# A change to a kernel

A Trainium2 kernel in raw Bass. Each change is traced through the code before it is run; then its result is given, and at the end why.

## The inputs

From the reference program:

~~~python
D_MODEL = 1024
BATCH = 1
SEQ = 1024
DEPTH = 1
DEC_BATCH = 8
DEC_SEQ = 4
PAST_LEN = 512
PAGE_SIZE = 128
N_BRANCH = 4
BRANCH_W = D_MODEL // 4
H_A = 4
HD_A = BRANCH_W // H_A
Q_BLOCK = 128
SB_BIAS_INIT = -8.0
H_B = 4
DK_B = BRANCH_W // H_B
DV_B = BRANCH_W // H_B
CHUNK_B = 64
W_C = BRANCH_W
H_C = 4
CONV_C = 4
RG_C = 8.0
W_D = BRANCH_W
POOL_WINDOWS = (2, 4, 8, 16)
POOL_G = len(POOL_WINDOWS)
POOL_HIST = max(POOL_WINDOWS) - 1
D_FF = 2816
CONV_F = 3
D_PLE = 256
EPS = 1e-6
IN_SIZES = (BRANCH_W,) * 10 + (N_BRANCH * D_MODEL,)
F32 = jnp.float32
kernel_name = 'hybrid_sb_hgrn2_rglru_pool_decoder_step'
~~~

The reference program's inputs, by name, type and shape:

~~~text
x_prompt: float32 [1, 1024, 1024]
x_sample: float32 [8, 4, 1024]
cache_k: float32 [1, 40, 128, 4, 64]
cache_v: float32 [1, 40, 128, 4, 64]
state_hgrn: float32 [1, 8, 4, 64, 64]
state_rglru_h: float32 [1, 8, 256]
state_rglru_conv: float32 [1, 8, 3, 256]
state_pool: float32 [1, 8, 15, 256]
state_ffn_conv: float32 [1, 8, 2, 5632]
page_table: int32 [8, 4]
p_prompt: float32 [1, 1, 1024, 256]
p_sample: float32 [1, 8, 4, 256]
norm_mix: float32 [1, 1024]
w_in: float32 [1, 1024, 6656]
q_norm: float32 [1, 64]
k_norm: float32 [1, 64]
sb_bias: float32 [1, 4]
lb_logits: float32 [1, 256]
hgrn_norm: float32 [1, 64]
conv_c_w: float32 [1, 4, 256]
conv_c_b: float32 [1, 256]
w_rg_a: float32 [1, 4, 64, 64]
b_rg_a: float32 [1, 256]
w_rg_x: float32 [1, 4, 64, 64]
b_rg_x: float32 [1, 256]
lam: float32 [1, 256]
w_pool: float32 [1, 4, 64, 64]
pool_scale: float32 [1, 256]
w_branch: float32 [1, 4, 256, 1024]
w_out: float32 [1, 1024, 1024]
norm_ffn: float32 [1, 1024]
w_up: float32 [1, 1024, 5632]
conv_f_w: float32 [1, 3, 5632]
conv_f_b: float32 [1, 5632]
w_down: float32 [1, 2816, 1024]
norm_ple: float32 [1, 1024]
w_ple_gate: float32 [1, 1024, 1024]
w_ple: float32 [1, 256, 1024]
~~~

## The kernel

This version passes the check below. Parts that the changes do not touch are left out, as marked.

~~~python
from contextlib import ExitStack
import numpy as np
import concourse.bass as bass
from concourse import mybir
F32 = mybir.dt.float32
F32R = mybir.dt.float32r
I32 = mybir.dt.int32
ALU = mybir.AluOpType
ACT = mybir.ActivationFunctionType
ds = bass.ds
P = 128
D = 1024
SEQ = 1024
DB, DL = 8, 4
NS = DB * DL
T = SEQ + NS
KD = D // P
HW = D // 4
HD = 64
# ... lines 20 to 24 left out
DPLE = 256
KP = DPLE // P
# ... lines 27 to 29 left out
SPANS = ((0, 512), (512, 512), (1024, NS))
HIST = 15
EXT = HIST + SEQ + DB * (HIST + DL)
# ... lines 33 to 38 stand in the diff
    at, n = {}, 0
    for name, width in entries:
        at[name] = n
        n += width
    return at, n
PAR, NPAR = table(("norm_mix", KD), ("norm_ffn", KD), ("norm_ple", KD), ("conv_c_w", 8), ("conv_c_b", 2),
                  ("b_rg_a", 2), ("b_rg_x", 2), ("lam", 2), ("pool_scale", 2), ("q_norm", 1), ("k_norm", 1),
                  ("hgrn_norm", 1), ("sb_head", NH), ("sb_row", 1))
CON, NCON = table(("ident", P), ("mean", P), ("headmean", P), ("bd", P), ("strict", P), ("notstrict", P),
                  ("newkeys", NS), ("notnewkeys", NS), ("invw", 2), ("corr", 2 * HIST), ("batch", DB))
NR = 23500
EARLY = 3
# ... lines 51 to 56 stand in the diff
          ("norms", 1), ("normed", 2), ("steps", 8), ("samples", 7))
def parts(place):
    first = 0
    for name, n in PLACES:
        if name == place:
            return range(first, first + n)
        first += n
    assert False, place
assert sum(n for _, n in PLACES) == 3 * UNITS
class Link:
# ... lines 67 to 69 left out
        for ins in inss:
# ... lines 71 to 73 left out
    def rounds(self, times, body):
        first = self.n
        body(0)
        per = self.n - first
        with self.eng.Fori(1, times) as i:
            self.base, self.n = i * per, first
            body(i)
            assert self.n == first + per
        self.base, self.n = 0, first + times * per
# ... lines 83 to 86 left out
def wait_prior(eng, sem, value):
    if not isinstance(value, int) or value > 0:
        eng.wait_ge(sem, value)
def program(nc, a, o):
    with ExitStack() as ctx:
        def sb(name, shape, dt=F32):
            return ctx.enter_context(nc.sbuf_tensor(name, shape, dt))
        sems = {}
        def S(name):
            if name not in sems:
                sems[name] = ctx.enter_context(nc.semaphore(name))
            return sems[name]
# ... lines 99 to 101 left out
        smasks = sb("smasks", [NS, 3, NS], I32)
# ... lines 103 to 105 left out
        H = sb("H", [P, KD, T])
# ... lines 107 to 110 left out
        Z = BIG[:, 0:16 * T].rearrange("p (c t) -> p c t", c=16)
        R0 = 16 * T
        ps = [ctx.enter_context(nc.psum_tensor(f"ps{s}", [P, 1536], F32)) for s in range(2)]
        pst = [ctx.enter_context(nc.psum_tensor(f"pst{s}", [P, 512], F32)) for s in range(2)]
# ... lines 115 to 119 left out
        def pc(name, j=0, n=1):
            return par[:, PAR[name] + j:PAR[name] + j + n]
# ... lines 122 to 154 left out
        xin = Z[:, 8:16, :]
# ... lines 156 to 161 left out
        atts = r.take(2, NS)
# ... lines 163 to 187 left out
        MIX = r.take(KD, T)
# ... lines 189 to 193 left out
        Uh = rounded("Uh", r.at, 2, KD, P)
        Ul = rounded("Ul", r.at + 2 * KD * P, 2, KD, P)
        ACC = Region(r.at - R0 + 4 * KD * P).take(T)
        Hh, Hl = rounded("Hh", -8 * T, KD, T), rounded("Hl", 0, KD, T)
        Ht = rounded("Ht", r.at - 2 * KD * P - 2 * T, 2, T)
        SPLIT = (0, 1, 6, 7, 2, 3, 4, 5)
        X = Z[:, 0:KD, :]
# ... lines 201 to 203 left out
        Ml = rounded("Ml", R0, KD, T)
        Fl = rounded("Fl", 8 * T, KD, T)
        Gh, Gl = rounded("Gh", R0, 2, T), rounded("Gl", R0 + 2 * T, 2, T)
        Dh, Dl = rounded("Dh", R0 + 4 * T, 2, KD, P), rounded("Dl", R0 + 4 * T + 2 * KD * P, 2, KD, P)
        assert 4 * T + 4 * KD * P <= at
        draw = Region(at).take(2, KD, P)
# ... lines 210 to 215 stand in the diff
        @block.sync
        def _(sp):
# ... lines 218 to 224 stand in the diff
            sp.dma_start(wrg, a["wrg"]).then_inc(S("cd_in"), 16)
            sp.dma_start(wpool, a["wpool"]).then_inc(S("cd_in"), 16)
            sp.dma_start(chist, a["chist"]).then_inc(S("cd_in"), 16)
# ... lines 228 to 239 left out
            def out(name, src, idx=None):
                nonlocal outs
                dst = o[name] if idx is None else o[name][idx]
                sp.dma_start(dst, src).then_inc(S("stored"), 16)
# ... lines 244 to 258 left out
            out("v_s", VT[0:NS, NCH, 0:HW])
# ... lines 260 to 293 left out
            def late_weights(i, v):
                src = a["wgl"][i, v] if isinstance(i, int) else a["wgl"][ds(i, 1), v].rearrange("o p k m -> (o p) k m")
                sp.dma_start(uraw[:, v % 2], src).then_inc(S(f"mg_in{v % 2}"), 16)
            def branch_weights(i, q):
                src = a["wb"][q] if isinstance(i, int) else \
                    a["wb"][ds(i * 2 + q, 1)].rearrange("o p n k m -> (o p) n k m")
                sp.dma_start(mwb[:, q], src).then_inc(S(("mw_in", "mb_in")[q]), 16)
# ... lines 301 to 321 left out
            sp.wait_ge(S("m_gate"), 4 * LATE)
            for q in range(2):
                sp.dma_start(X[:, q, :], a["x"][q]).then_inc(S(f"x_in{q}"), 16)
            def tiles(r, src):
                for half in range(2):
                    if isinstance(r, int) and r == 0:
# ... lines 328 to 330 left out
                    sp.dma_start(uraw[:, half], src(half)).then_inc(S(f"uw_in{half}"), 16)
            def outer(name, i, half):
                x = a[name]
                return x[i * 2 + half] if isinstance(i, int) else x[ds(i * 2 + half, 1)].rearrange("o p k m -> (o p) k m")
            def up_weights(c):
                tiles(c + UP, lambda half: a["wu"][c, :, half] if isinstance(c, int) else
                      a["wu"][ds(c, 1), :, half].rearrange("o p k m -> (o p) k m"))
            tiles(0, lambda half: outer("wo", 0, half))
# ... lines 339 to 345 stand in the diff
            up_weights(1)
            sp.wait_ge(S("n2_h"), 8)
            sp.dma_start(draw, a["wd"][0]).then_inc(S("d_in"), 16)
# ... lines 349 to 354 left out
                tiles(i + PLE, lambda half: outer("wpg", i, half))
            gate_weights(0)
            sp.wait_ge(S("d_lo"), NF // 2)
# ... lines 358 to 364 stand in the diff
            sp.wait_ge(S("stored"), outs)
            sp.wait_ge(S("y_out0"), 64)
            sp.wait_ge(S("y_out1"), 64)
        @block.tensor
        def _(pe):
            def dense(out, w, rhs, kk, first=True, last=True):
                ins = None
                for k in range(kk):
                    for t0, n in SPANS:
                        ins = nc.tensor.matmul(out[:, t0:t0 + n], w[:, k], rhs[:, k, t0:t0 + n],
                                               start=first and k == 0, stop=last and k == kk - 1)
                return ins
            def whole(out, w, rhs):
                ins = None
                for t0, n in SPANS:
                    ins = nc.tensor.matmul(out[:, t0:t0 + n], w, rhs[:, t0:t0 + n], start=True, stop=True)
                return ins
            def gate(p, halves=(0, 1)):
# ... lines 383 to 388 left out
                for k in range(4 * halves[0], 4 * halves[-1] + 4):
                    ins = nc.tensor.matmul(gbank, gw[:, u % 2, k], H[:, k, part * PART:part * PART + PART],
# ... lines 391 to 393 left out
            def dense3(out, w, x, kk, ready=None):
                for k in range(kk):
# ... lines 396 to 403 stand in the diff
                if k == KD - 2:
                    ins.then_inc(S("n1_read"), 1)
                    pe.wait_ge(S("con_in"), 16)
                    pe.wait_ge(S("n1_ss"), 8)
                    for g, (t0, n) in enumerate(SPANS):
                        if g == 2:
                            pe.wait_ge(S("n1_ln"), 1)
                        nc.tensor.matmul(pst[g % 2][:, 0:n], cc("mean"), SS[:, t0:t0 + n], start=True, stop=True)\
                            .then_inc(S("norm_sum"), 1)
                pe.wait_ge(S("n1_x"), k + 1)
                for s in range(2):
                    if k == 0:
                        pe.wait_ge(S(f"zw_in{s}"), 16)
                    ins = dense(ps[s], zw[:, s, k:k + 1], H[:, k:k + 1], 1, k == 0, k == KD - 1)
                    if k == KD - 1:
                        ins.then_inc(S(f"z_done{s}"), 1)
            def z_round(i):
                for s in range(2):
                    pe.wait_ge(S(f"zw_in{s}"), i * 16 + 16)
                    wait_prior(pe, S(f"z_free{s}"), i)
                    for k in range(KD):
                        if isinstance(i, int) and s == 0:
                            pe.wait_ge(S("n1_h"), k + 1)
                        ins = dense(ps[s], zw[:, s, k:k + 1], H[:, k:k + 1], 1, k == 0, k == KD - 1)
# ... lines 428 to 431 left out
            def unit(u, w, x, ready):
# ... lines 433 to 435 left out
                elif u >= 4:
                    pe.wait_ge(S("vt_free"), u - 3)
                whole(ps[u % 2], w, x).then_inc(S("cd_done"), 1)
            def tokens(t):
                n = P if t < NCH else NS
# ... lines 441 to 444 left out
                for k in range(KD):
                    ins = nc.tensor.matmul(ps[t % 2][0:n, 0:512], H[:, k, t * P:t * P + n], wvi[:, k, :],
# ... lines 447 to 462 left out
            for i in range(2):
# ... lines 464 to 518 left out
                for g in range(4):
                    bank = ps[g // 2][:, (g % 2) * 512:(g % 2) * 512 + 512]
                    first = True
                    for hh in range(2):
                        for c in (2 * g, 2 * g + 1):
                            dst = bank[:, (2 * hh + c % 2) * P:(2 * hh + c % 2) * P + P]
                            if c:
                                nc.tensor.matmul(dst, Sall[:, c, :], QE[:, c * P:c * P + P], start=first,
                                                 stop=False, skip_group_check=True)
                                first = False
                            ins = nc.tensor.matmul(dst, VT[:, c, HW + i * P:HW + i * P + P], att[:, c, hh, :],
                                                   start=first, stop=True, skip_group_check=True)
                            first = False
                ins.then_inc(S("b_odone"), 1)
                pe.wait_ge(S("s0_in"), 16)
                first = True
                for hh in range(2):
                    for b in range(DB):
# ... lines 537 to 539 left out
                        first = False
# ... lines 541 to 615 left out
            for i in range(2):
                ins = nc.tensor.matmul(ps[0][:, PAST:PAST + NS], QSall[:, i, :], Z[:, KA + i, SEQ:T],
# ... lines 618 to 620 left out
            for j in range(PAGES):
                ins = nc.tensor.transpose(pst[0][:, j * P:j * P + P], beta[:, 0, j * P:j * P + P], cc("ident"))
            ins = nc.tensor.transpose(pst[1][0:NS, 0:P], beta[:, 0, PAST:PAST + NS], cc("ident"))
            ins.then_inc(S("a_tdone"), 1)
            pe.wait_ge(S("a_tfree"), tgroups[32] + 2)
            for i in range(2):
                nc.tensor.matmul(ps[1][:, i * P:i * P + P], VT[0:NS, NCH, i * P:i * P + P], wT[0:NS, 1, 0:P],
# ... lines 628 to 637 left out
            def m_round(i):
                for u in range(8):
# ... lines 640 to 644 left out
                    if u >= EARLY:
                        v = u - EARLY
                        pe.wait_ge(S("m_lo"), i * LATE + (v + 1))
                        if v == 0:
                            if isinstance(i, int):
                                pe.wait_ge(S("h_lo"), KD)
                                pe.wait_ge(S("h_hi"), KD)
# ... lines 652 to 658 stand in the diff
                        wait_prior(pe, S("m_pfree"), i * 8 + (u - 1))
                    if u >= EARLY or u == 1:
                        wait_prior(pe, S("m_pfree"), i * 8 + (u if u > 1 else 0))
# ... lines 662 to 664 left out
            pe.wait_ge(S("m_sig"), 32)
            def o_round(i):
                for q in range(2):
# ... lines 668 to 674 stand in the diff
            whole(ps[0], cc("mean"), nSS).then_inc(S("norm_sum"), 1)
            pe.wait_ge(S("norm_rs"), 2)
# ... lines 677 to 688 stand in the diff
                    for half in range(2):
                        pe.wait_ge(S("u_lo"), i * 4 + (2 * UP + 2 * q + half + 1))
                        if q == 0:
                            wait_prior(pe, S(f"u_free{half}"), i * 2)
# ... lines 693 to 700 stand in the diff
            rounds(pe, 11, u_round)
            down(10)
            pe.wait_ge(S("r_ss"), 16)
            whole(ps[0], cc("mean"), dSS).then_inc(S("norm_sum"), 1)
            pe.wait_ge(S("norm_rs"), 3)
            pe.wait_ge(S("g_ready"), NF + 1)
            def embedding(i, q):
# ... lines 708 to 714 stand in the diff
                    if first and q == 0:
                        embedding(i, q)
# ... lines 717 to 723 stand in the diff
            rounds(pe, 4, p_round)
        @block.scalar
        def _(act):
            link = Link(act, S("act_chain"))
            def rstd(src, dst):
                link(nc.scalar.activation(dst, src, ACT.Ln, bias=epsc))
                return nc.scalar.activation(dst, dst, ACT.Exp, scale=-0.5)
# ... lines 731 to 743 stand in the diff
                nc.scalar.activation(RS[:, t0:t0 + n], pst[g % 2][:, 0:n], ACT.Ln, bias=epsc).then_inc(S("n1_ln"), 1)
            act.wait_ge(S("n1_ln"), 3)
            nc.scalar.activation(RS, RS, ACT.Exp, scale=-0.5).then_inc(S("norm_rs"), 1)
            act.wait_ge(S("c_abs"), 1)
            nc.scalar.activation(small[:, 4:6], small[:, 2:4], ACT.Exp, scale=-1.0).then_inc(S("c_exp"), 1)
            def z_round(i):
                for s in range(2):
                    act.wait_ge(S(f"z_done{s}"), i + 1)
                    ins = nc.scalar.activation(Z[:, ds(i * 2 + s, 1), :] if not isinstance(i, int) else Z[:, i * 2 + s:i * 2 + s + 1, :],
                                               ps[s][:, 0:T].rearrange("p (o t) -> p o t", o=1), ACT.Copy)
# ... lines 754 to 756 left out
            for i in range(2):
                act.wait_ge(S("cd_done"), 2 * i + 1)
                nc.scalar.activation(cR[:, i], ps[0][:, 0:T], ACT.Sigmoid, bias=pc("b_rg_a", i)).then_inc(S("cd_free"), 1)
                act.wait_ge(S("cd_done"), 2 * i + 2)
                ins = nc.scalar.activation(cI[:, i], ps[1][:, 0:T], ACT.Sigmoid, bias=pc("b_rg_x", i))
                ins.then_inc(S("cd_free"), 1)
            def tokens(t):
                n = P if t < NCH else NS
                act.wait_ge(S("vt_done"), t + 1)
                nc.scalar.activation(VT[0:n, t, :], ps[t % 2][0:n, 0:512], ACT.Copy).then_inc(S("vt_free"), 1)
# ... lines 767 to 769 left out
            for i in range(2):
                act.wait_ge(S("cd_done"), 5 + i)
                nc.scalar.activation(Z[:, XD + i, :], ps[i][:, 0:T], ACT.Copy, scale=pc("pool_scale", i))\
# ... lines 773 to 775 left out
            for i in range(2):
                if i:
                    act.wait_ge(S("c_scanned"), 1)
                link(nc.scalar.activation(cA, cR[:, i], ACT.Exp, scale=small[:, 20 + i:21 + i]))
                nc.scalar.activation(cB, cA, ACT.Square).then_inc(S("c_a"), 1)
                nc.scalar.activation(cR[:, i], cR[:, i], ACT.Tanh, scale=small[:, 22 + i:23 + i]).then_inc(S("c_a"), 1)
# ... lines 782 to 788 left out
            def gate_out(p):
# ... lines 790 to 792 left out
                nc.scalar.activation(gstage[:, p % 2], gbank, ACT.Copy).then_inc(S("gate_out"), 1)
# ... lines 794 to 796 left out
            link(nc.scalar.activation(tA, tA, ACT.Exp, scale=-1.0))
            nc.scalar.activation(tA, tA, ACT.Ln, bias=1.0).then_inc(S("b_act_pre"), 1)
            act.wait_ge(S("b_dve_pre"), 1)
            nc.scalar.activation(f2, f2, ACT.Sigmoid, scale=-1.0).then_inc(S("b_act_pre"), 1)
# ... lines 801 to 807 left out
            for i in range(2):
# ... lines 809 to 817 left out
                nc.scalar.activation(bE, bd_, ACT.Exp, scale=-1.0).then_inc(S("b_kexp"), 1)
                gate_out(parts(f"start{i}")[-2 if i == 0 else 0])
                for g in range(3):
# ... lines 821 to 823 left out
                    nc.scalar.activation(kdt[0:m, 4 * g:4 * g + w // P, :].rearrange("p c m -> p (c m)"),
                                         pst[(3 * i + g) % 2][0:m, 0:w], ACT.Copy).then_inc(S("b_tfree"), 1)
# ... lines 826 to 828 left out
                for l, m in enumerate(LEVELS):
# ... lines 830 to 837 left out
                    nc.scalar.activation(kv[:, :, 0, :], dv[:, :, 0, :], ACT.Exp, scale=-1.0).then_inc(S("b_exps"), 1)
# ... lines 839 to 870 left out
            def sticks(n):
# ... lines 872 to 876 left out
                nc.scalar.activation(keep[:, n % 2, 0:w], ps[n % 2][:, 0:w], ACT.Sigmoid,
                                     scale=-HD ** -0.5, bias=negb[:, h:h + 1]).then_inc(S("a_stick"), 1)
                nc.scalar.activation(beta[:, n % 2, 0:w], ps[n % 2][:, 0:w], ACT.Sigmoid,
                                     scale=HD ** -0.5, bias=pc("sb_head", h)).then_inc(S("a_scfree"), 1)
# ... lines 881 to 901 left out
            nc.scalar.activation(keep[:, 0, 0:PAST + NS], ps[0][:, 0:PAST + NS], ACT.Sigmoid,
                                 scale=-HD ** -0.5, bias=negb[:, 4:5]).then_inc(S("as_stick"), 1)
            nc.scalar.activation(beta[:, 0, 0:PAST + NS], ps[0][:, 0:PAST + NS], ACT.Sigmoid,
                                 scale=HD ** -0.5, bias=pc("sb_row")).then_inc(S("as_stick"), 1)
            def split_high(j):
                if j < KD:
                    if j >= 2:
                        act.wait_ge(S("h_lo"), j - 1)
                    nc.scalar.activation(Ht[:, j % 2], H[:, SPLIT[j]], ACT.Copy).then_inc(S("h_t"), 1)
                if j >= 1:
                    act.wait_ge(S("h_lo"), j)
                    nc.scalar.activation(Hh[:, SPLIT[j - 1]], H[:, SPLIT[j - 1]], ACT.Copy).then_inc(S("h_hi"), 1)
# ... lines 914 to 917 left out
            nc.scalar.activation(wT[:, 0, 0:PAST], pst[0][:, 0:PAST], ACT.Copy).then_inc(S("a_tfree"), 1)
            nc.scalar.activation(wT[0:NS, 1, 0:P], pst[1][0:NS, 0:P], ACT.Copy).then_inc(S("a_tfree"), 1)
            for j in range(2, KD + 1):
                split_high(j)
            def late_high(i, v):
                act.wait_ge(S(f"mg_in{v % 2}"), i * (16 * (3 - v % 2)) + 16 * (v // 2 + 1))
                nc.scalar.activation(Uh[:, v % 2], uraw[:, v % 2], ACT.Copy).then_inc(S("m_hi"), 1)
            def m_round(i, last=False):
                for u in range(8):
                    if u < EARLY:
                        act.wait_ge(S("mw_in"), i * 32 + 32)
                    else:
                        act.wait_ge(S("m_gate"), i * LATE + (u - EARLY + 1))
# ... lines 931 to 944 left out
            def tile_high(r, half):
                act.wait_ge(S(f"uw_in{half}"), r * 16 + 16)
                nc.scalar.activation(Uh[:, half], uraw[:, half], ACT.Copy).then_inc(S("u_hi"), 1)
            for half in range(2):
                tile_high(0, half)
            for k in range(KD):
                act.wait_ge(S("mix_ready"), k + 1)
                nc.scalar.activation(Hh[:, k], MIX[:, k], ACT.Copy).then_inc(S("h_hi"), 1)
            def o_squares(i):
                for q in range(2):
# ... lines 955 to 957 left out
                    src = X[:, i * 2 + q:i * 2 + q + 1, :] if isinstance(i, int) else X[:, ds(i * 2 + q, 1), :]
                    wait_prior(act, S("r_ss"), i * 2 + q)
                    nc.scalar.activation(nSQ.rearrange("p (o t) -> p o t", o=1), src, ACT.Square)\
# ... lines 961 to 965 left out
            for k in range(KD):
                act.wait_ge(S("split_raw"), k + 1)
                nc.scalar.activation(Hh[:, k], ntmp[:, k % 2], ACT.Copy).then_inc(S("split_hi"), 1)
            act.wait_ge(S("tables_in"), 64)
            def u_round(i, last=False):
                def at(x, q):
                    c = i * 2 + q
                    return x[:, c:c + 1] if isinstance(i, int) else x[:, ds(c, 1)]
                for q in range(2):
                    for half in range(2):
                        act.wait_ge(S(f"u_done{half}"), i * 2 + (q + 1))
                        if half == 0:
                            if q or not isinstance(i, int) or i:
                                act.wait_ge(S("g_ready"), i * 2 + q)
                            fp = small[:, 64:72]
                            link(nc.scalar.activation(fp.rearrange("p (o e) -> p o e", o=1), at(fpar, q), ACT.Copy))
                        src = ps[half][:, 0:T]
                        nc.scalar.activation(V[:, half], src, ACT.Identity, scale=fp[:, 4 * half + 2:4 * half + 3],
                                             bias=fp[:, 4 * half + 3:4 * half + 4]).then_inc(S("u_tap"), 1)
                        fo = at(FO, q)[:, :, half, :]
                        nc.scalar.activation(fo[:, :, 0:2], src[:, SEQ - 2:SEQ].rearrange("p (o e) -> p o e", o=1),
                                             ACT.Copy).then_inc(S(f"u_read{half}"), 1)
                        nc.scalar.activation(
                            fo[:, :, 2:18].rearrange("p o (b e) -> p (o b) e", b=DB),
                            src[:, SEQ:T].rearrange("p (b t) -> p b t", b=DB)[:, :, 2:4], ACT.Copy)\
                            .then_inc(S(f"u_read{half}"), 1)
                        if not (last and q):
                            tile_high(i * 2 + (UP + q + 1), half)
                        if q == 1 and half == 0:
                            act.wait_ge(S("d_in"), i * 16 + 16)
                            wait_prior(act, S("d_done"), i * 8)
                            nc.scalar.activation(Dh, draw, ACT.Copy).then_inc(S("d_hi"), 1)
                    act.wait_ge(S("u_free0"), i * 2 + (q + 1))
                    nc.scalar.activation(V[:, 0], V[:, 0], ACT.Gelu_apprx_tanh).then_inc(S("u_gelu"), 1)
                    act.wait_ge(S("split_raw"), i * 2 + (KD + q + 1))
                    nc.scalar.activation(Gh[:, q], V[:, 0], ACT.Copy).then_inc(S("split_hi"), 1)
            link.rounds(10, u_round)
            u_round(10, True)
            act.preload_act_table_set("natural_log_exp_and_others")
# ... lines 1005 to 1011 stand in the diff
            act.wait_ge(S("d_in"), 16 * (NF // 2 + 1))
            act.wait_ge(S("d_done"), 88)
            for q in range(2):
                nc.scalar.activation(Dh[:, :, q:q + 1], draw[:, :, q:q + 1], ACT.Copy).then_inc(S("d_hi"), 1)
            act.wait_ge(S("pe_in"), 16)
            nc.scalar.activation(Gh, V, ACT.Copy).then_inc(S("h_hi"), 1)
            act.wait_ge(S("norm_sum"), 5)
            rstd(ps[0][:, 0:T], dRS).then_inc(S("norm_rs"), 1)
            for k in range(KD):
                act.wait_ge(S("split_raw"), NF + KD + k + 1)
                nc.scalar.activation(Hh[:, k], ntmp[:, k % 2], ACT.Copy).then_inc(S("split_hi"), 1)
            def p_round(i, last=False):
                for q in range(2):
                    act.wait_ge(S("p_gate"), i * 2 + (q + 1))
                    if not isinstance(i, int) or i:
                        act.wait_ge(S("y_ready"), i * 2 + (q - 1))
                    nc.scalar.activation(sigp[:, q], ps[0][:, 0:T], ACT.Sigmoid).then_inc(S("p_gfree"), 1)
                    if not last:
                        act.wait_ge(S(f"uw_in{q}"), i * 16 + 16 * (PLE + 2))
                        nc.scalar.activation(Uh[:, q], uraw[:, q], ACT.Copy).then_inc(S("u_hi"), 1)
                        act.wait_ge(S(f"p_done{q}"), i + 1)
                        src = draw[:, :, q + 2:q + 3] if isinstance(i, int) else draw[:, :, ds(i * 2 + (q + 2), 1)]
                        nc.scalar.activation(Dh[:, :, q:q + 1], src, ACT.Copy).then_inc(S("d_hi"), 1)
            rounds(act, 3, p_round)
            p_round(3, True)
        @block.vector
        def _(dve):
# ... lines 1039 to 1052 stand in the diff
            dve.wait_ge(S("norm_rs"), 1)
            dve.wait_ge(S("n1_read"), 1)
            for k in range(KD):
# ... lines 1056 to 1059 left out
                v.tensor_tensor(H[:, k, :], H[:, k, :], RS, ALU.mult).then_inc(S("n1_h"), 1)
# ... lines 1061 to 1063 left out
            link(v.tensor_scalar(p_, e_, 2.0, None, ALU.add))
# ... lines 1065 to 1068 left out
            for n in range(7, 0, -1):
                link(v.scalar_tensor_tensor(p_, p_, 1.0 / (2 * n + 1), s2, ALU.add, ALU.mult))
            link(v.tensor_scalar(p_, p_, 1.0, 2.0, ALU.add, ALU.mult))
            link(v.tensor_tensor(p_, p_, s_, ALU.mult))
            link(v.tensor_tensor(p_, p_, small[:, 0:2], ALU.add))
# ... lines 1074 to 1077 left out
            for i in range(2):
                dve.wait_ge(S(f"z_free{i}"), 1)
                x, y = Z[:, XC + i, :], cX[:, i]
                w = [pc("conv_c_w", 2 * j + i) for j in range(4)]
# ... lines 1082 to 1084 left out
                link(v.tensor_scalar(y[:, 0:SEQ], x[:, 0:SEQ], w[3], pc("conv_c_b", i), ALU.mult, ALU.add),
                     v.tensor_scalar(ys, cext[:, :, 3:7], w[3], pc("conv_c_b", i), ALU.mult, ALU.add))
                for j in (2, 1, 0):
                    d = 3 - j
                    link(v.scalar_tensor_tensor(y[:, d:SEQ], x[:, 0:SEQ - d], w[j], y[:, d:SEQ], ALU.mult, ALU.add),
                         v.scalar_tensor_tensor(ys, cext[:, :, j:j + 4], w[j], ys, ALU.mult, ALU.add))
                dve.sem_inc(S("cd_ready"), 1)
            for i in range(2):
# ... lines 1093 to 1100 left out
                src, dst = dE, dF
                for w in ((1, 2), (1, 2, 4, 8))[i]:
                    top = w == (2, 8)[i]
                    if top:
                        link(v.tensor_tensor(dst[HD:P, 2 * w - 1:EXT], src[HD:P, 2 * w - 1:EXT],
                                             src[HD:P, w - 1:EXT - w], ALU.add),
                             v.tensor_copy(dst[0:HD, HIST:EXT], src[0:HD, HIST:EXT]))
                    else:
                        link(v.tensor_tensor(dst[:, 2 * w - 1:EXT], src[:, 2 * w - 1:EXT], src[:, w - 1:EXT - w],
                                             ALU.add))
                    src, dst = dst, src
                link(v.tensor_tensor(src[:, HIST:2 * HIST], src[:, HIST:2 * HIST], cc("corr", HIST, i * HIST),
# ... lines 1113 to 1120 left out
            for i in range(2):
                dve.wait_ge(S("c_a"), 2 * i + 2)
                v.scalar_tensor_tensor(cB, cB, 1.0, cR[:, i], ALU.add, ALU.mult).then_inc(S("c_1ma2"), 1)
# ... lines 1124 to 1147 left out
            for i in range(2):
                v.tensor_tensor_scan(bB[:, i], rmask, bB[:, i], 0.0, ALU.mult, ALU.add).then_inc(S("b_cum"), 1)
# ... lines 1150 to 1273 left out
            for h in range(NH):
                rows = slice((h % 2) * HD, (h % 2) * HD + HD)
                src = qm[rows, h, SEQ:T].rearrange("p (b t) -> p b t", b=DB)
# ... lines 1277 to 1314 left out
            broken(0, PAST + NS, PAST, NS, cc("newkeys", NS), cc("notnewkeys", NS)).then_inc(S("as_w"), 1)
            def split_low(j):
                dve.wait_ge(S("h_t"), j + 1)
                v.tensor_tensor(Hl[:, SPLIT[j]], H[:, SPLIT[j]], Ht[:, j % 2].bitcast(F32), ALU.subtract)\
# ... lines 1319 to 1330 left out
            def m_round(i):
                for q in range(2):
                    for n in range(4):
# ... lines 1334 to 1342 left out
                        elif n < 3:
                            v.tensor_tensor(ACC, ACC, sig, ALU.add).then_inc(S("m_added"), 1)
                            dve.wait_ge(S("m_added"), i * 8 + (u + 1))
                        else:
                            c = i * 2 + q
                            dst = MIX[:, c:c + 1, :] if isinstance(i, int) else MIX[:, ds(c, 1), :]
                            v.tensor_tensor(dst, ACC.rearrange("p (o t) -> p o t", o=1),
                                            sig.rearrange("p (o t) -> p o t", o=1), ALU.add)\
# ... lines 1351 to 1354 left out
            for k in range(KD):
                dve.wait_ge(S("h_hi"), KD + k + 1)
                v.tensor_tensor(Ml[:, k], MIX[:, k], Hh[:, k].bitcast(F32), ALU.subtract).then_inc(S("h_lo"), 1)
            link(v.memset(nSS, 0.0))
            def o_round(i):
# ... lines 1360 to 1366 stand in the diff
                    dve.wait_ge(S("r_sq"), i * 2 + (q + 1))
                    v.tensor_tensor(nSS, nSS, nSQ, ALU.add).then_inc(S("r_ss"), 1)
                    dve.wait_ge(S("r_ss"), i * 2 + (q + 1))
            rounds(dve, 4, o_round)
            dve.wait_ge(S("norm_rs"), 2)
            def normed(scale, rs, chunks, splits):
                def raw(k):
                    if k >= 2:
                        dve.wait_ge(S("n2_h"), chunks + k - 1)
                    v.scalar_tensor_tensor(ntmp[:, k % 2], X[:, k, :], pc(scale, k), rs, ALU.mult, ALU.mult)\
                        .then_inc(S("split_raw"), 1)
                raw(0)
                for k in range(KD):
                    if k < KD - 1:
                        raw(k + 1)
                    dve.wait_ge(S("split_hi"), splits + k + 1)
# ... lines 1383 to 1388 stand in the diff
                    c = i * 2 + q
# ... lines 1390 to 1396 stand in the diff
                        xs = x[:, SEQ:T].rearrange("p (b t) -> p b t", b=DB)
                        fh = (FH[:, c, half] if isinstance(i, int) else
                              FH[:, ds(c, 1), half].rearrange("p o b t -> p (o b) t"))
                        link(v.scalar_tensor_tensor(y[:, 1:SEQ], x[:, 0:SEQ - 1], w1, y[:, 1:SEQ], ALU.mult, ALU.add),
                             v.scalar_tensor_tensor(ys[:, :, 1:], xs[:, :, 0:3], w1, ys[:, :, 1:], ALU.mult, ALU.add),
                             v.scalar_tensor_tensor(ys[:, :, 0:1], fh[:, :, 1:2], w1, ys[:, :, 0:1], ALU.mult,
                                                    ALU.add))
# ... lines 1404 to 1415 stand in the diff
                    v.tensor_tensor(Gl[:, q], V[:, 0], Gh[:, q].bitcast(F32), ALU.subtract)\
                        .then_inc(S("g_ready"), 1)
            link.rounds(11, u_round)
# ... lines 1419 to 1425 stand in the diff
                v.tensor_tensor(dSS, dSS, dSQ, ALU.add).then_inc(S("r_ss"), 1)
            dve.wait_ge(S("norm_rs"), 3)
            normed("norm_ple", dRS, KD, NF + KD)
            def p_round(i):
                for q in range(2):
                    c = i * 2 + q
                    dve.wait_ge(S("p_gfree"), i * 2 + (q + 1))
                    dve.wait_ge(S(f"p_done{q}"), i + 1)
# ... lines 1434 to 1436 left out
                    x = X[:, c:c + 1, :] if isinstance(i, int) else X[:, ds(c, 1), :]
                    v.tensor_tensor(yout[:, q:q + 1, :], x, sigp[:, q:q + 1, :], ALU.add).then_inc(S("y_ready"), 1)
            rounds(dve, 4, p_round)
        @block.gpsimd
        def _(pool):
# ... lines 1442 to 1461 left out
            def late_low(n, v):
                pool.wait_ge(S("m_hi"), n)
                nc.gpsimd.tensor_tensor(Ul[:, v % 2], uraw[:, v % 2], Uh[:, v % 2].bitcast(F32), ALU.subtract)\
# ... lines 1465 to 1469 left out
            def tile_low(r, half):
                pool.wait_ge(S("u_hi"), r * 2 + (half + 1))
                nc.gpsimd.tensor_tensor(Ul[:, half], uraw[:, half], Uh[:, half].bitcast(F32), ALU.subtract)\
# ... lines 1473 to 1477 left out
            def w_round(i, last=False):
                for half in range(2):
                    tile_low(i * 2 + (UP + 1), half)
                if not last:
                    tile_low(i * 2 + (UP + 2), 0)
                pool.wait_ge(S("d_hi"), i + 1)
                nc.gpsimd.tensor_tensor(Dl, draw, Dh.bitcast(F32), ALU.subtract).then_inc(S("d_lo"), 1)
                if not last:
# ... lines 1486 to 1488 left out
            def p_low(i):
                for q in range(2):
                    tile_low(i + PLE, q)
                    pool.wait_ge(S("d_hi"), i * 2 + (NF // 2 + q + 1))
                    src = draw[:, :, q:q + 1] if isinstance(i, int) else draw[:, :, ds(i * 2 + q, 1)]
                    nc.gpsimd.tensor_tensor(Dl[:, :, q:q + 1], src, Dh[:, :, q:q + 1].bitcast(F32), ALU.subtract)\
                        .then_inc(S("d_lo"), 1)
                if isinstance(i, int):
                    pool.wait_ge(S("h_hi"), 2 * KD + 1)
                    nc.gpsimd.tensor_tensor(Gl, V, Gh.bitcast(F32), ALU.subtract).then_inc(S("g_ready"), 1)
            def y_round(i):
                for q in range(2):
                    pool.wait_ge(S("y_ready"), i * 2 + (q + 1))
                    dst = (o["y"][i * 2 + q] if isinstance(i, int) else
                           o["y"][ds(i * 2 + q, 1)].rearrange("o p t -> (o p) t"))
                    pool.dma_start(dst, yout[:, q]).then_inc(S(f"y_out{q}"), 16)
# ... lines 1505 to 1604 left out
    ins = {k[3:]: nc.dram_tensor(k, v.shape, mybir.dt.from_np(v.dtype), kind="ExternalInput").ap()
           for k, v in arrays.items()}
# ... lines 1607 to 1628 left out
~~~

## The check

Each version is built for the chip and then run in the instruction-level simulator with its race detector on. The run must end, and the outputs must be finite and agree with the reference within bounds. A version can fail by a data race, a semaphore race, a deadlock, NaN or inf, wrong values, a read of memory that it has not written, or a refusal by the build. The simulator fills memory that was never written with NaN and refuses most reads of bytes that still belong to an earlier tile.

## Change 1, to the kernel above

~~~diff
--- before.py
+++ after.py
@@ -33,6 +33,7 @@
 XC, FB, QB, KA, XD, GC, GB, QA = range(0, 16, 2)
 Z_COLS = (1792, 1024, 768, 256, 2304, 2048, 1536, 0)
 BRANCH_AT = (QA, GB, GC, XD)
+X_SEMS = (0, 1, 2, 3, 4, 4, 5, 5)
 LEVELS = (64, 32, 16, 8, 4, 2, 1)
 NL = len(LEVELS) + 1
 def table(*entries):
@@ -51,6 +52,8 @@
 LATE = 8 - EARLY
 UP = KD // 2
 PLE = UP + NF
+DOWN_SLOTS = (0, 2, 1, 0, 1, 0, 1, 2)
+ADDED = tuple(sum(3 if s == 2 else 1 for s in DOWN_SLOTS[:d + 1]) for d in range(KD))
 PART = T // 3
 UNITS = 4 * EARLY
 PLACES = (("start0", 4), ("states0", 3), ("levels0", 3), ("start1", 2), ("states1", 3), ("levels1", 3),
@@ -210,6 +213,10 @@
         V = Region(at + 2 * KD * P).take(2, T)
         dSQ, dSS, dRS = ntmp[:, 0], ntmp[:, 1], nRS
         sigp, yout = V, Region(at + 2 * KD * P + 2 * T).take(2, T)
+        def slot(s):
+            if s == 2:
+                return [pst[0][:, 0:512], pst[1][:, 0:512], ps[0][:, T:T + NS]]
+            return [ps[s][:, t0:t0 + n] for t0, n in SPANS]
         def m_slot(u):
             return u % 2 if u < EARLY else 1
         block = ctx.enter_context(nc.Block())
@@ -218,7 +225,7 @@
             sp.dma_start(zw[:, 0], a["wz"][0]).then_inc(S("zw_in0"), 16)
             sp.dma_start(par[:], a["par"]).then_inc(S("params_in"), 16)
             for k in range(KD):
-                sp.dma_start(xin[:, k, :], a["x"][k]).then_inc(S(f"x_in{k // 2}"), 16)
+                sp.dma_start(xin[:, k, :], a["x"][k]).then_inc(S(f"x_in{X_SEMS[k]}"), 16)
                 if k == 0:
                     sp.dma_start(zw[:, 1], a["wz"][1]).then_inc(S("zw_in1"), 16)
             sp.dma_start(con[:], a["con"]).then_inc(S("con_in"), 16)
@@ -339,7 +346,7 @@
             with sp.Fori(1, 4) as i:
                 tiles(i, lambda half: outer("wo", i, half))
                 for q in range(2):
-                    sp.wait_ge(S(f"x_in{q}"), i * 16 + 32)
+                    sp.wait_ge(S(f"x_in{q}"), i * 16 + 16)
                     sp.dma_start(X[:, ds(i * 2 + q, 1), :], a["x"][ds(i * 2 + q, 1)].rearrange("o p t -> p o t"))\
                         .then_inc(S(f"x_in{q}"), 16)
             up_weights(0)
@@ -358,7 +365,7 @@
             sp.dma_start(draw, a["wpl"]).then_inc(S("d_in"), 16)
             sp.wait_ge(S("g_ready"), NF)
             sp.dma_start(V, a["pe"]).then_inc(S("pe_in"), 16)
-            sp.wait_ge(S("d_added"), 88)
+            sp.wait_ge(S("d_added"), 11 * ADDED[-1])
             out("ffn_out", FO[:])
             with sp.Fori(1, 4) as i:
                 gate_weights(i)
@@ -396,8 +403,8 @@
                     if ready is not None:
                         pe.wait_ge(S(ready[0]), ready[1] + k + 1)
                     for wp, xp in ((0, 0), (0, 1), (1, 0)):
-                        for t0, n in SPANS:
-                            ins = nc.tensor.matmul(out[:, t0:t0 + n], w[wp][:, k], x[xp][:, k, t0:t0 + n],
+                        for (t0, n), dst in zip(SPANS, slot(out)):
+                            ins = nc.tensor.matmul(dst, w[wp][:, k], x[xp][:, k, t0:t0 + n],
                                                    start=(k == 0 and wp == xp), stop=(k == kk - 1 and wp == 1))
                 return ins
             for k in range(KD):
@@ -652,7 +659,7 @@
                             pe.wait_ge(S("m_pfree"), i * 8 + EARLY)
                         else:
                             pe.wait_ge(S("m_sig"), i * 8 + u)
-                        dense3(ps[0], (Uh[:, v % 2], Ul[:, v % 2]), (Hh, Hl), KD).then_inc(S("m_gate"), 1)
+                        dense3(0, (Uh[:, v % 2], Ul[:, v % 2]), (Hh, Hl), KD).then_inc(S("m_gate"), 1)
                     elif u == 0:
                         wait_prior(pe, S("m_sig"), i * 8)
                     else:
@@ -668,7 +675,7 @@
                     pe.wait_ge(S("u_lo"), i * 2 + (q + 1))
                     if q or not isinstance(i, int):
                         wait_prior(pe, S("r_added"), i * 2 + (q - 1) if not isinstance(i, int) else 0)
-                    dense3(ps[q], (Uh[:, q], Ul[:, q]), (Hh, Ml), KD,
+                    dense3(q, (Uh[:, q], Ul[:, q]), (Hh, Ml), KD,
                            ("h_lo", KD) if q == 0 and isinstance(i, int) else None).then_inc(S(f"r_done{q}"), 1)
             rounds(pe, 4, o_round)
             pe.wait_ge(S("r_ss"), 8)
@@ -677,12 +684,15 @@
             def down(i):
                 pe.wait_ge(S("g_ready"), i * 2 + 2)
                 pe.wait_ge(S("d_lo"), i + 1)
-                for d in range(KD):
-                    if d < 2:
-                        pe.wait_ge(S(f"u_free{d}"), (i * 2 + 3) if not isinstance(i, int) or i < 10 else 22)
+                for d, s in enumerate(DOWN_SLOTS):
+                    before = [e for e in range(d) if DOWN_SLOTS[e] == s]
+                    if before:
+                        pe.wait_ge(S("d_added"), i * ADDED[-1] + ADDED[before[-1]])
+                    elif s == 2:
+                        wait_prior(pe, S("d_added"), i * ADDED[-1])
                     else:
-                        pe.wait_ge(S("d_added"), i * 8 + (d - 1))
-                    dense3(ps[d % 2], (Dh[:, :, d], Dl[:, :, d]), (Gh, Gl), 2).then_inc(S("d_done"), 1)
+                        pe.wait_ge(S(f"u_free{s}"), (i * 2 + 3) if not isinstance(i, int) or i < 10 else 22)
+                    dense3(s, (Dh[:, :, d], Dl[:, :, d]), (Gh, Gl), 2).then_inc(S("d_done"), 1)
             def u_round(i):
                 first = isinstance(i, int) and i == 0
                 for q in range(2):
@@ -693,8 +703,9 @@
                         elif first:
                             pe.wait_ge(S(f"u_free{half}"), 1)
                         else:
-                            pe.wait_ge(S("d_added"), i * 8 + (half - 1))
-                        dense3(ps[half], (Uh[:, half], Ul[:, half]), (Hh, Fl), KD,
+                            last = max(d for d in range(KD) if DOWN_SLOTS[d] == half)
+                            pe.wait_ge(S("d_added"), i * ADDED[-1] + (ADDED[last] - ADDED[-1]))
+                        dense3(half, (Uh[:, half], Ul[:, half]), (Hh, Fl), KD,
                                ("n2_h", 0) if first and q == half == 0 else None).then_inc(S(f"u_done{half}"), 1)
                     if q == 0 and not first:
                         down(i - 1)
@@ -708,7 +719,7 @@
                 pe.wait_ge(S("d_lo"), i * 2 + (NF // 2 + q + 1))
                 if q or not isinstance(i, int):
                     pe.wait_ge(S("p_efree"), i * 2 + q)
-                dense3(ps[1], (Dh[:, :, q], Dl[:, :, q]), (Gh, Gl), KP).then_inc(S(f"p_done{q}"), 1)
+                dense3(1, (Dh[:, :, q], Dl[:, :, q]), (Gh, Gl), KP).then_inc(S(f"p_done{q}"), 1)
             def p_round(i):
                 first = isinstance(i, int)
                 for q in range(2):
@@ -717,7 +728,7 @@
                     pe.wait_ge(S("u_lo"), i * 2 + (2 * PLE + q + 1))
                     if q or not first:
                         pe.wait_ge(S("p_gfree"), i * 2 + q)
-                    dense3(ps[0], (Uh[:, q], Ul[:, q]), (Hh, Fl), KD, ("n2_h", KD) if first and q == 0 else None)\
+                    dense3(0, (Uh[:, q], Ul[:, q]), (Hh, Fl), KD, ("n2_h", KD) if first and q == 0 else None)\
                         .then_inc(S("p_gate"), 1)
                     if q or not first:
                         embedding(i, q)
@@ -731,13 +742,10 @@
             epsc = small[:, 90:91]
             act.wait_ge(S("consts"), 1)
             for k in range(KD):
-                act.wait_ge(S(f"x_in{k // 2}"), 32)
+                act.wait_ge(S(f"x_in{X_SEMS[k]}"), 16 * X_SEMS.count(X_SEMS[k]))
                 if k >= 2:
                     act.wait_ge(S("n1_ss"), k - 1)
                 nc.scalar.activation(SQ[:, k % 2], xin[:, k, :], ACT.Square).then_inc(S("n1_sq"), 1)
-                if k == 0:
-                    act.wait_ge(S("params_in"), 16)
-                nc.scalar.activation(H[:, k], xin[:, k, :], ACT.Copy, scale=pc("norm_mix", k)).then_inc(S("n1_x"), 1)
             act.preload_act_table_set("natural_log_exp_and_others")
             for g, (t0, n) in enumerate(SPANS):
                 act.wait_ge(S("norm_sum"), g + 1)
@@ -1005,7 +1013,7 @@
             for q in range(2):
                 tile_high(PLE, q)
             for d in range(KD):
-                act.wait_ge(S("d_added"), 80 + d + 1)
+                act.wait_ge(S("d_added"), 10 * ADDED[-1] + ADDED[d])
                 if d:
                     act.wait_ge(S("r_ss"), 8 + d)
                 nc.scalar.activation(dSQ, X[:, d, :], ACT.Square).then_inc(S("r_sq"), 1)
@@ -1039,14 +1047,16 @@
             v = nc.vector
             link = Link(dve, S("dve_chain"))
             v.memset(small[:, 90:91], EPS).then_inc(S("consts"), 1)
+            dve.wait_ge(S("params_in"), 16)
             for k in range(KD):
+                dve.wait_ge(S(f"x_in{X_SEMS[k]}"), 16 * X_SEMS.count(X_SEMS[k]))
+                v.tensor_scalar(H[:, k, :], xin[:, k, :], pc("norm_mix", k), None, ALU.mult).then_inc(S("n1_x"), 1)
                 dve.wait_ge(S("n1_sq"), k + 1)
                 if k == 0:
                     v.tensor_copy(SS, SQ[:, 0]).then_inc(S("n1_ss"), 1)
                 else:
                     dve.wait_ge(S("n1_ss"), k)
                     v.tensor_tensor(SS, SS, SQ[:, k % 2], ALU.add).then_inc(S("n1_ss"), 1)
-            dve.wait_ge(S("params_in"), 16)
             link(v.tensor_scalar(small[:, 0:2], pc("lam", 0, 2), -1.0, 0.0, ALU.mult, ALU.max))
             v.scalar_tensor_tensor(small[:, 2:4], small[:, 0:2], 2.0, pc("lam", 0, 2), ALU.mult, ALU.add)\
                 .then_inc(S("c_abs"), 1)
@@ -1360,7 +1370,7 @@
                 for q in range(2):
                     c = i * 2 + q
                     x = X[:, c:c + 1, :] if isinstance(i, int) else X[:, ds(c, 1), :]
-                    dve.wait_ge(S(f"x_in{q}"), i * 16 + 48)
+                    dve.wait_ge(S(f"x_in{q}"), i * 16 + 32)
                     dve.wait_ge(S(f"r_done{q}"), i + 1)
                     v.tensor_tensor(x, x, ps[q][:, 0:T].rearrange("p (o t) -> p o t", o=1), ALU.add)\
                         .then_inc(S("r_added"), 1)
@@ -1383,6 +1393,11 @@
                     v.tensor_tensor(Fl[:, k], ntmp[:, k % 2], Hh[:, k].bitcast(F32), ALU.subtract)\
                         .then_inc(S("n2_h"), 1)
             normed("norm_ffn", nRS, 0, 0)
+            def add_down(d):
+                s = DOWN_SLOTS[d]
+                pieces = zip(SPANS, slot(s)) if s == 2 else [((0, T), ps[s][:, 0:T])]
+                for (t0, n), src in pieces:
+                    v.tensor_tensor(X[:, d, t0:t0 + n], X[:, d, t0:t0 + n], src, ALU.add).then_inc(S("d_added"), 1)
             dve.wait_ge(S("tables_in"), 64)
             def u_round(i):
                 for q in range(2):
@@ -1390,7 +1405,6 @@
                     fp = small[:, 64:72]
                     for half in range(2):
                         dve.wait_ge(S("u_tap"), i * 4 + (2 * q + half + 1))
-                        dve.wait_ge(S(f"u_read{half}"), i * 4 + (2 * q + 2))
                         y, x = V[:, half], ps[half][:, 0:T]
                         w0, w1 = fp[:, 4 * half:4 * half + 1], fp[:, 4 * half + 1:4 * half + 2]
                         ys = y[:, SEQ:T].rearrange("p (b t) -> p b t", b=DB)
@@ -1404,12 +1418,12 @@
                         link(v.scalar_tensor_tensor(y[:, 2:SEQ], x[:, 0:SEQ - 2], w0, y[:, 2:SEQ], ALU.mult, ALU.add),
                              v.scalar_tensor_tensor(ys[:, :, 2:], xs[:, :, 0:2], w0, ys[:, :, 2:], ALU.mult, ALU.add),
                              v.scalar_tensor_tensor(ys[:, :, 0:2], fh, w0, ys[:, :, 0:2], ALU.mult, ALU.add))
+                        dve.wait_ge(S(f"u_read{half}"), i * 4 + (2 * q + 2))
                         dve.sem_inc(S(f"u_free{half}"), 1)
                     if q == 0 and not isinstance(i, int):
                         for d in range(KD):
                             dve.wait_ge(S("d_done"), i * 8 + (d - 7))
-                            v.tensor_tensor(X[:, d, :], X[:, d, :], ps[d % 2][:, 0:T], ALU.add)\
-                                .then_inc(S("d_added"), 1)
+                            add_down(d)
                     dve.wait_ge(S("u_gelu"), i * 2 + (q + 1))
                     v.tensor_tensor(V[:, 0], V[:, 0], V[:, 1], ALU.mult).then_inc(S("split_raw"), 1)
                     dve.wait_ge(S("split_hi"), i * 2 + (KD + q + 1))
@@ -1419,7 +1433,7 @@
             link(v.memset(dSS, 0.0))
             for d in range(KD):
                 dve.wait_ge(S("d_done"), 80 + d + 1)
-                v.tensor_tensor(X[:, d, :], X[:, d, :], ps[d % 2][:, 0:T], ALU.add).then_inc(S("d_added"), 1)
+                add_down(d)
                 dve.wait_ge(S("r_sq"), 8 + d + 1)
                 if d:
                     dve.wait_ge(S("r_ss"), 8 + d)
~~~

### Trace

1. Hunks in order.
- `X_SEMS = (0,1,2,3,4,4,5,5)`: maps load k to `x_in0..5`.
- `DOWN_SLOTS`, `ADDED`: PSUM slot per down chunk, cumulative `d_added` counts.
- `slot(s)`: s=2 gives `pst[0]`, `pst[1]`, `ps[0][:, T:T+NS]`.
- SP: loads use `X_SEMS`; the `x_in{q}` wait goes from `i*16+32` to `i*16+16`; the `d_added` wait from 88 to `11*ADDED[-1]`.
- PE: `dense3` takes a slot number; `down` and `u_round` get new `d_added` waits.
- ACT: new `x_in` waits; the scaled copy into `H` and its `params_in` wait are removed; new `d_added` count in the tail.
- DVE: writes `H` by `tensor_scalar`, raises `n1_x`; `x_in` wait becomes `i*16+32`; `add_down`; the `u_read{half}` wait moves from before the taps to just before `sem_inc(u_free)`.

2. Constants. `ADDED` over slots (0,2,1,0,1,0,1,2) is 1, 4, 5, 6, 7, 8, 9, 12. `add_down` increments once for slots 0 and 1 and three times for slot 2, so a `down` gives 12. SP waits 132, replacing 88 = 11×8; both count 11 downs. T = 1056.

3. `x_in` counts. Loads 0 to 3 each give 16 on their own semaphore; loads 4,5 share `x_in4` and 6,7 share `x_in5`, and both consumers wait `16*count` = 32, the full total. In the later phase `x_in{q}` (q = 0, 1) starts at 16 instead of 32. The reload after `m_gate` brings it to 32; DVE at i=0 waits 32. SP at i=1 waits `16+16` = 32 before issuing the DMA that brings it to 48; DVE at i=1 waits 48. At i=3 SP waits 64 and DVE waits 80. One DMA per semaphore is in flight at a time, so each wait has one meaning. Uses of `x_in2`, `x_in3` in left-out lines cannot be checked.

4. `H` written on DVE. Operands: SBUF out, SBUF in, pointer scalar from `par`, legal on VectorE. `dve.wait_ge(S("params_in"), 16)` now stands before the loop, covering both `norm_mix` and the later `lam` reads. Can DVE and ACT block each other? ACT square k waits `x_in` and `n1_ss >= k-1`; DVE k waits `x_in`, then `n1_sq >= k+1`; no cycle. PE waits `n1_x >= k+1` as before. DVE rewrites `H` only after `norm_rs` and `n1_read`; `norm_rs` comes from ACT after `norm_sum`, and `n1_read` from PE matmuls that followed `n1_x`. For k = 6, 7 the left-out lines 1056 to 1059 decide and are unchanged. ACT's removed `params_in` wait: its first `par` read printed is `pc("b_rg_a", i)` after `cd_done`, and earlier it waits `c_abs`, raised by DVE after `params_in`. That chain covers it.

5. Slot 2 banks. `ps[0]` is 1536 fp32, three banks; columns 1024..1056 (slot 0, third span) and 1056..1088 (slot 2, third piece) share bank 2. Does `start=True` of one group clear the other's bits mid-group? The Trainium skill, "PSUM — Partial Sum Buffer", says a first matmul clears bits over the whole bank but not data, and matmuls complete in program order. Each `dense3` finishes its accumulations before the next begins, so only finished groups lose bits. Values stay right.

6. Does PE write bank 2 of `ps[0]` while DVE reads it? `down(i)` by hand, base B = 12i:
- d=0, slot 0: waits `u_free0`.
- d=1, slot 2: `before` is empty, so `wait_prior(pe, S("d_added"), i*12)`, only the previous `down`. It writes `ps[0][:, 1056:1088]`.
- DVE, on `d_done >= 8i+1`, runs `add_down(0)`, reading `ps[0][:, 0:1056]`, which includes bank 2. Nothing holds PE's d=1 until `d_added >= B+1`. In DVE's order, though, `add_down(0)` comes after half 1's taps, and PE reaches d=1 without waiting on `u_free1`; whether the two overlap depends on timing, but no semaphore separates them.
- d=3, slot 0: waits `B+ADDED[0]` = B+1 only. It writes columns 1024..1056 of bank 2 while DVE's `add_down(1)` third piece reads 1056..1088 of the same bank, all 128 partitions. PE d=2 waits `u_free1`, which precedes all adds; so d=3 can start once d=2's matmuls are issued and `add_down(0)` has ended, and nothing orders it against the three reads of `add_down(1)`.
- d=7, slot 2: waits B+4, writes bank 2 while `add_down(5)` (count B+8) may read it.
- Next up tile, half 0: waits `(i-1)*12 + 8` in the `u_round` index; it writes `ps[0]` bank 2 while `add_down(7)` (count up to 12) reads it.
The same page states that a TensorE write and a VectorE read on one bank and quadrant collide even at disjoint columns. These pairs are unordered on the first `down`, in round i=1.

7. Byte-level reuse in `down`. d=4 waits B+5 (add of d=2), d=5 B+6, d=6 B+7, d=7 B+4; up half 1 waits count 9 of the previous down. Each equals the end of the last reader of those bytes. For i=10 `u_free` waits 22, and the tail ACT waits `120+ADDED[d]`, the end of `add_down(d)`. Counts reach 132, so no wait asks for more `d_added` than it gets. Earlier readers of `pst` lie phases back, behind the chain through `h_lo` and `norm_rs`.

8. Moved `u_read` wait. ACT: `activation(V[:, half], src, ...)` raises `u_tap`, then two copies read `src[:, SEQ-2:SEQ]` (bank 1) and `src[:, SEQ:T]` (bank 2), each raising `u_read`. DVE now waits only `u_tap >= 1` at i=0, q=0, half=0, then reads `x[:, 0:SEQ-1]` (banks 0 and 1) and `xs` (bank 2) of `ps[0]`. Are ACT's two copies done by then? No line says so: the `u_read0 >= 2` wait now comes after the taps. DVE's first tap is released by the end of the `V` activation, and ACT's copies follow that activation in ACT's own program order with no wait. The PSUM page counts a ScalarE read against a VectorE read on one bank and quadrant as a collision. PE's overwrite is still held, since `u_free` follows the `u_read` wait. The read against read on banks 1 and 2 remains, in the very first FFN unit.

9. Remaining call sites. `dense3(0)`, `dense3(q)`, `dense3(half)`, `dense3(1)` expand to the same three spans of `ps[s]` as before. No SBUF or PSUM space is added; column 1088 is under 1536.

10. Weighing. Semaphore counts agree (steps 2, 3, 7), and no deadlock or unwritten read appears. Two unordered PSUM bank sharings exist. The first met is ACT and DVE reading banks 1 and 2 of `ps[0]` at i=0 (step 8); next, PE writing bank 2 of `ps[0]` against DVE's `add_down` reads in the first `down` (step 6), with several unordered pairs per round. The bytes are disjoint or read-only, so a detector that tracks bytes alone would let it pass. The forecast is a data race reported as a PSUM bank conflict.

Verdict before the run: it fails with a data race (chance of passing: 14 in 100).

### Result

The version failed with a data race.

~~~text
PsumBankConflict: PSUM bank conflict (core 0): DVE READ(ps0) and the earlier Activation READ(ps0) both use PSUM bank 1, partitions 0-31, and nothing orders them: the earlier instruction is Activation instruction #377 and engine DVE is only synchronized with Activation instructions through #376.
Prior Instruction I-6240 : ACT Activation out=[dt.float32@FO_set:[[792, 128], [1, 2]]] in=[dt.float32@ps0_set+1022:[[1536, 128], [1, 2]], 0, 1, 0] func=ActivationFunctionType.Copy  update:S[u_read0]++1
Current Instruction I-8004 : DVE TensorScalarPtr wait:S[u_tap]>=1 out=[dt.float32@BIG_set+27393:[[40396, 128], [1, 1023]]] in=[dt.float32@ps0_set:[[1536, 128], [1, 1023]], dt.float32@small_set+65:[[96, 128], [1, 1]], dt.float32@BIG_set+27393:[[40396, 128], [1, 1023]]] op0=AluOpType.mult reverse0=False op1=AluOpType.add reverse1=False apply_transpose=False is_tensor_scalar_addr=False is_scalar_tensor_tensor=True is_tensor_tensor_scan=False negate_second_output=False  update:S[dve_chain]++1
~~~

## Trying a fix

Step 8 found it: I-6240 is ACT's #377, its copy from `ps0` column 1022, in bank 1; DVE's I-8004 waits only `u_tap`, reaching #376. The `u_read` wait must precede the taps. Step 6's bank 2 pairs need ordering too, on both PE and DVE.

~~~diff
--- before.py
+++ after.py
@@ -55,4 +55,6 @@
 DOWN_SLOTS = (0, 2, 1, 0, 1, 0, 1, 2)
 ADDED = tuple(sum(3 if s == 2 else 1 for s in DOWN_SLOTS[:d + 1]) for d in range(KD))
+DOWN_BANKS = ((0, 2), (1,), (2,))
+DOWN_DONE = (2, 2, 3, 4, 5, 8, 8, 8)
 PART = T // 3
 UNITS = 4 * EARLY
@@ -686,5 +688,5 @@
                 pe.wait_ge(S("d_lo"), i + 1)
                 for d, s in enumerate(DOWN_SLOTS):
-                    before = [e for e in range(d) if DOWN_SLOTS[e] == s]
+                    before = [e for e in range(d) if DOWN_SLOTS[e] in DOWN_BANKS[s]]
                     if before:
                         pe.wait_ge(S("d_added"), i * ADDED[-1] + ADDED[before[-1]])
@@ -704,5 +706,5 @@
                             pe.wait_ge(S(f"u_free{half}"), 1)
                         else:
-                            last = max(d for d in range(KD) if DOWN_SLOTS[d] == half)
+                            last = max(d for d in range(KD) if DOWN_SLOTS[d] in DOWN_BANKS[half])
                             pe.wait_ge(S("d_added"), i * ADDED[-1] + (ADDED[last] - ADDED[-1]))
                         dense3(half, (Uh[:, half], Ul[:, half]), (Hh, Fl), KD,
@@ -1406,4 +1408,5 @@
                     for half in range(2):
                         dve.wait_ge(S("u_tap"), i * 4 + (2 * q + half + 1))
+                        dve.wait_ge(S(f"u_read{half}"), i * 4 + (2 * q + 2))
                         y, x = V[:, half], ps[half][:, 0:T]
                         w0, w1 = fp[:, 4 * half:4 * half + 1], fp[:, 4 * half + 1:4 * half + 2]
@@ -1419,9 +1422,8 @@
                              v.scalar_tensor_tensor(ys[:, :, 2:], xs[:, :, 0:2], w0, ys[:, :, 2:], ALU.mult, ALU.add),
                              v.scalar_tensor_tensor(ys[:, :, 0:2], fh, w0, ys[:, :, 0:2], ALU.mult, ALU.add))
-                        dve.wait_ge(S(f"u_read{half}"), i * 4 + (2 * q + 2))
                         dve.sem_inc(S(f"u_free{half}"), 1)
                     if q == 0 and not isinstance(i, int):
                         for d in range(KD):
-                            dve.wait_ge(S("d_done"), i * 8 + (d - 7))
+                            dve.wait_ge(S("d_done"), i * 8 + (DOWN_DONE[d] - 8))
                             add_down(d)
                     dve.wait_ge(S("u_gelu"), i * 2 + (q + 1))
@@ -1433,5 +1435,5 @@
             link(v.memset(dSS, 0.0))
             for d in range(KD):
-                dve.wait_ge(S("d_done"), 80 + d + 1)
+                dve.wait_ge(S("d_done"), 80 + DOWN_DONE[d])
                 add_down(d)
                 dve.wait_ge(S("r_sq"), 8 + d + 1)
~~~

DVE's taps again follow both ACT copies. In bank 2, adds 0 and 5 wait until PE has written chunks 1 and 7; chunk 3 waits for add 1, and the next up half 0 for add 7. Chunk 1 needs no current add and chunk 7 only finished ones, so no cycle forms. The remaining risk is a hidden fault in first use of `pst` by the downs, or in left-out waits. Passing is likely. Chance of passing: 84 in 100.

The patched version passed the check.

The run confirms that the message's fault is gone; it was not run on a chip. The patch cures it by real order, and takes back the later `u_read` wait. The bank 2 order for step 6's pairs was tested only together with that wait; the code and the bank rule call for it, but no run shows the check reporting its absence. It gives up overlap: up half 0 now waits for all eight adds, where the kernel before the change waited for seven, and adds 0 and 5 wait for chunks 1 and 7 as well as their own.

## Why change 1 failed

The deciding rule: two engines may not use one PSUM bank and quadrant unordered, reads against reads included. The Trainium skill, "PSUM — Partial Sum Buffer", reports for trn2 that a ScalarE read colliding with a VectorE read raises an error status and mostly returns wrong data, so a run on a chip can end with that error and wrong values when the two overlap (not run). Before the change, the `u_read` wait held the taps until both ACT copies had finished.

The trace in hindsight. Step 8 decided it, and its claim holds. The result settles step 10's doubt: the detector tracks banks and counts read against read.

Step 6's second fault, bank 2 of `ps[0]` shared by slots 0 and 2, was not reached, since the run stopped earlier. The patched version orders those pairs and passes, but no run shows what the check would say with the `u_read` wait restored alone. Steps 3, 4 and 7 rested partly on left-out lines: other `x_in` uses, the `H` rewrite for k = 6, 7, and earlier `pst` readers. The patched version passes with those lines unchanged.

To carry over. When a change moves a wait past instructions that read or write PSUM, list by bank and quadrant what other engines read or write there in the opened window. Two reads from different engines on one bank and quadrant need ordering just as a write does.
